# A change to a kernel

A Trainium2 kernel in raw Bass. Each change is traced through the code before it is run; then its result is given, and at the end why.

## The inputs

From the reference program:

~~~python
D_MODEL = 1024
BATCH = 1
SEQ = 1024
DEPTH = 1
ATTN_HEADS = 4
HEAD_DIM = 64
V_DIM = 2 * HEAD_DIM
ATTN_WIDTH = ATTN_HEADS * V_DIM
QK_WIDTH = ATTN_HEADS * 2 * HEAD_DIM
POOL_WINDOWS = (2, 4, 8, 16)
POOL_GROUPS = len(POOL_WINDOWS)
POOL_GROUP_DIM = 128
POOL_WIDTH = POOL_GROUPS * POOL_GROUP_DIM
N_BRANCHES = 2
GATE_WIDTH = N_BRANCHES * D_MODEL
IN_COLS = 2 * QK_WIDTH + ATTN_WIDTH + POOL_WIDTH + GATE_WIDTH
D_FF = 4 * D_MODEL
BLOCK_Q = 128
EPS = 1e-6
NEG_BIG = -1e30
kernel_name = "hybrid_diffattn_pool_gated_block"
_drawn_inputs = setup_inputs
def setup_inputs(seed: int = 0) -> dict:
    key = jax.random.key(seed)
    ks = jax.random.split(key, 20)
    f = jnp.float32
    nrm = lambda k, shape, s: jax.random.normal(k, shape, f) * s
    return {
        "x": jax.random.normal(ks[0], (BATCH, SEQ, D_MODEL), f),
        "norm1_g": 1.0 + nrm(ks[1], (DEPTH, D_MODEL), 0.1),
        "w_in": nrm(ks[2], (DEPTH, D_MODEL, IN_COLS), D_MODEL ** -0.5),
        "b_gate": nrm(ks[3], (DEPTH, GATE_WIDTH), 0.1),
        "q_norm_g": 1.0 + nrm(ks[4], (DEPTH, HEAD_DIM), 0.1),
        "k_norm_g": 1.0 + nrm(ks[5], (DEPTH, HEAD_DIM), 0.1),
        "lam_params": nrm(ks[6], (DEPTH, 4, HEAD_DIM), 0.1),
        "subln_g": 1.0 + nrm(ks[7], (DEPTH, V_DIM), 0.1),
        "pool_w": nrm(ks[8], (DEPTH, POOL_GROUPS, POOL_GROUP_DIM, POOL_GROUP_DIM), POOL_GROUP_DIM ** -0.5),
        "pool_scale": 1.0 + nrm(ks[9], (DEPTH, POOL_WIDTH), 0.1),
        "w_up_attn": nrm(ks[10], (DEPTH, ATTN_WIDTH, D_MODEL), ATTN_WIDTH ** -0.5),
        "w_up_pool": nrm(ks[11], (DEPTH, POOL_WIDTH, D_MODEL), POOL_WIDTH ** -0.5),
        "w_o": nrm(ks[12], (DEPTH, D_MODEL, D_MODEL), D_MODEL ** -0.5),
        "norm2_g": 1.0 + nrm(ks[13], (DEPTH, D_MODEL), 0.1),
        "w_mlp_in": nrm(ks[14], (DEPTH, D_MODEL, D_FF), D_MODEL ** -0.5),
        "w_mlp_out": nrm(ks[15], (DEPTH, D_FF, D_MODEL), D_FF ** -0.5),
    }
def setup_inputs(seed=0):
    import zlib
    import numpy as np
    out = dict(_drawn_inputs(seed))
    spreads = {}
    factors = {}
    for name, (base, spread) in spreads.items():
        noise = np.random.default_rng([zlib.crc32(name.encode()), seed]).standard_normal(out[name].shape)
        drawn = base * np.exp(spread * noise) if base else spread * noise
        out[name] = __import__('jax').numpy.asarray(drawn.astype(out[name].dtype))
    for name, factor in factors.items():
        out[name] = (out[name] * factor).astype(out[name].dtype)
    return out
~~~

## The kernel

This version passes the check below. Parts that the changes do not touch are left out, as marked.

~~~python
from contextlib import ExitStack
import concourse.bass as bass
from concourse import mybir
F32 = mybir.dt.float32
F32R = mybir.dt.float32r
ALU = mybir.AluOpType
ACT = mybir.ActivationFunctionType
AX = mybir.AxisListType
P = 128
KB = 1024
def trunk_layer(nc, x, norm1_g, w_in, b_gate, q_norm_g, k_norm_g, lam_params, subln_g,
                pool_w, pool_scale, w_up_attn, w_up_pool, w_o, norm2_g, w_mlp_in, w_mlp_out, v_and_high, x_low,
                g1_cols, vec_cols, y):
    _, SEQ, D = x.shape
    HEAD = q_norm_g.shape[1]
    VDIM = subln_g.shape[1]
    HEADS = w_up_attn.shape[1] // VDIM
# ... lines 18 to 23 left out
    T = SEQ // P
    KD = D // P
    HT = SEQ // 2
# ... lines 27 to 32 left out
    HALVES = (slice(0, HT), slice(HT, SEQ))
    ALL = slice(None)
# ... lines 35 to 42 left out
    with ExitStack() as ctx:
        BASE = 1152
        arena_used = []
        def at(name, kb, shape, dt=F32):
            off = BASE + int(kb * KB)
            size = 4
            for n in shape[1:]:
                size *= n
            arena_used.append(off + size)
            return nc.alloc_sbuf_tensor_at(name, shape, dt, offset=off)
        def both(name, kb, shape, apart):
            return (at(name + "_hi", kb, shape, F32R), at(name + "_lo", kb + apart, shape, F32R))
        featT = both("featT", 0, [P, KD, SEQ], 32)
# ... lines 56 to 83 left out
        mergedT = at("mergedT", 32, [P, KD, SEQ])
        LOW, HIGH = slice(0, HT), slice(HT, SEQ)
        GP = 2 * D // (2 * P)
        QG4 = KD // 2
        TOP, BOTTOM = slice(0, QG4), slice(QG4, KD)
# ... lines 89 to 110 left out
        OUTS = 2 * KD
        QK, QN = KD // 2, T // 2
        PAIRS = FF // (2 * P)
        QUARTERS = PAIRS // 4
# ... lines 115 to 127 stand in the diff
        pair_f = [at(f"pair_f{i}", kb + 16, [P, 7, QK, P]) for i, kb in enumerate((160, 64))]
        c11, c21, c22, c12 = (at(f"c{n}", kb, [P, HT]) for n, kb in ((11, 208), (21, 210), (22, 212), (12, 214)))
        u_tile = [at(f"u_tile{i}", 144 + 2 * i, [P, HT]) for i in range(4)]
# ... lines 131 to 141 stand in the diff
        o22_lo = at("o22_lo", 208, [P, 4, HT], F32R)
        p7_acc = at("p7_acc", 208, [P, QN, HT])
        o_t3, o_t2, o_t4 = (at(f"o_t{n}", kb, [P, 4, HT]) for n, kb in ((3, 72), (2, 80), (4, 88)))
        o_t3_lo, o_t2_lo, o_t4_lo = (at(f"o_t{n}_lo", kb, [P, 4, HT], F32R) for n, kb in ((3, 72), (2, 80), (4, 88)))
        u_store = nc.dram_tensor("u_store", [7, PAIRS, P, HT], F32, kind="Internal").ap()
# ... lines 147 to 149 left out
        res_store = nc.dram_tensor("res_store", [KD, P, SEQ], F32, kind="Internal").ap()
# ... lines 151 to 185 left out
        bank = ctx.enter_context(nc.psum_tensor("bank", [P, 8, 512], F32))
        POOLED, PROJ, TB, OUT = 4, 5, 6, 7
# ... lines 188 to 191 left out
        raw_in = [sem(f"raw_in{i}") for i in range(4)]
        block_in = [sem(f"block_in{i}") for i in range(8)]
# ... lines 194 to 200 stand in the diff
        u_out = [sem(f"u_out{i}") for i in range(7)]
        acc_in = [sem(f"acc_in{i}") for i in range(2)]
        s_in = [sem(f"s_in{i}") for i in range(3)]
        vec_in, y_out = sem("vec_in"), sem("y_out")
        zeroed, const_ready = sem("zeroed"), sem("const_ready")
# ... lines 206 to 233 left out
        wo_left = sem("wo_left")
# ... lines 235 to 238 left out
        t_f, t_hi, t_ready, p_done, first_copied, up_sum, relu_done, u_ready, s_ready = (sem(n) for n in (
# ... lines 240 to 242 left out
        def wait(eng, s, value):
            if not isinstance(value, int) or value > 0:
                eng.wait_ge(s, value)
# ... lines 246 to 377 left out
        def out_half(n):
            return 1 if n < KD else 0
# ... lines 380 to 401 stand in the diff
            return pair_raw[p if p < 2 else 2 + p % 2]
        def b_quarter(p, q):
            return pair_place(p)[(slice(None),) + QUARTER[q]]
        def wo_leaves(eng, p, i):
            left = i // 2 + 1
            if left == 4:
                eng.wait_ge(wo_full, OUTS - 1 + p)
            else:
                eng.wait_ge(wo_left, 3 * p + left)
        def turn(p, i):
# ... lines 412 to 419 stand in the diff
        DOWN = 7 * QUARTERS
        LAST_S = DOWN - 1
        LAST_PARTS = [(t, HALVES[0]) for t in range(QN - 1)] + [(QN - 1, slice(i * HT // 2, (i + 1) * HT // 2))
                                                                for i in range(2)]
        def last_bank(i):
            return 4 + i if i < QN else QN - 1
# ... lines 426 to 437 left out
        def _(sp):
# ... lines 439 to 616 left out
            def load_res(n):
                d = out_tile_of(n)
                src = v_and_high[d][:, HT:] if n < KD else x_low[d]
                sp.dma_start(res[n % 3][:], src).then_inc(res_in[n % 3], 16)
# ... lines 621 to 626 stand in the diff
            load_gate_a(4)
# ... lines 628 to 650 left out
            load_wo(7)
# ... lines 652 to 665 stand in the diff
                sp.dma_start(u_store[q, p], tile[:]).then_inc(u_out[q], 16)
            def load_s(n):
                c, q = divmod(n, 7)
                sp.wait_ge(u_out[q], 16 * 4 * (c + 1))
                wait(sp, d_tile, 4 * (n - 2))
                sp.dma_start(s_raw[n % 3][:], u_store[q, 4 * c:4 * c + 4].rearrange("q p c -> p q c")).then_inc(s_in[n % 3], 16)
            def load_acc(half):
                for d in range(KD):
                    sp.dma_start(acc[:, d, HALVES[half]], res_store[d][:, HALVES[half]]).then_inc(acc_in[half], 16)
            def load_o(c, b):
                rows = mlp_out_v[:, 8 * c:8 * c + 8, :].rearrange("p (q two) c -> p two q c", two=2)
                sp.dma_start(o_raw[c % 2][b][:], rows[:, b // 2, :, HALVES[b % 2]]).then_inc(o_in[c % 2][b], 16)
            for p in range(PAIRS):
# ... lines 679 to 684 stand in the diff
                if p == PAIRS - 1:
                    sp.wait_ge(p_done, turn(p, P1))
                    load_s(1)
                    sp.wait_ge(p_done, turn(p, P6))
                    load_o(0, 1)
                    sp.wait_ge(p_done, turn(p, P2))
# ... lines 691 to 704 stand in the diff
                sp.wait_ge(u_ready, 4 * p + 3)
                store_u(D4, p, u_tile[2])
                for i, q in enumerate((D7, D5, D6)):
# ... lines 708 to 745 left out
        def _(pool):
# ... lines 747 to 779 left out
            for half in range(2):
# ... lines 781 to 787 left out
                pool.tensor_tensor(diagonals[:], ident[:].unsqueeze(1).to_broadcast([P, 4, P]),
                                   x_rstd[:, four].unsqueeze(2).to_broadcast([P, 4, P]), ALU.mult).then_inc(diag_ready, 1)
            qk_inverse(0)
            qk_inverse(1)
            for g in range(ALL_ROWS):
                if rows_at(g, SUM_LAG):
                    output_scale((g - SUM_LAG) % 4, g - SUM_LAG)
                if g < ROWS and g % 2 == 0 and 2 <= g // 2 + 1 < STEPS:
# ... lines 796 to 816 stand in the diff
                pool.tensor_tensor(p7_acc[:, t, :], p7_acc[:, t, :], shared[:, t, :], ALU.add).then_inc(folded, 1)
                pool.tensor_tensor(acc[:, QN + t, LOW], acc[:, QN + t, LOW], shared[:, t, :], ALU.add).then_inc(folded, 1)
            for i, first in ((D4, 0), (D5, QN)):
                for t in range(QN):
# ... lines 821 to 825 left out
        def _(act):
# ... lines 827 to 1143 left out
            def gain(n):
                d = out_tile_of(n)
                z = (z_low, z_high)[out_half(n)]
                act.wait_ge(res_ready, n + 1)
                nc.scalar.activation(z[:, d % QK, d // QK], res[n % 3][:], ACT.Copy,
# ... lines 1149 to 1169 stand in the diff
                    if second:
                        act.wait_ge(wo_full, OUTS)
                    else:
                        act.wait_ge(wo_left, 5)
                    nc.scalar.activation(featT[0][:, QK * second + 2 * i:QK * second + 2 * i + 2, LOW], z_low[:, two, second],
                                         ACT.Copy).then_inc(side_hi2, 1)
            def t_split_hi(p, i):
                par = p % 2
                src = (pair_f[par][:, P5], pair_f[par][:, P4], b_quarter(p, 0), pair_f[par][:, P6], b_quarter(p, 2),
                       pair_f[par][:, P7], b_quarter(p, 3))[i]
                act.wait_ge(pair_in[par], 16 * (p // 2 + 1))
                if i in (P5, P6, P4, P7):
                    act.wait_ge(t_f, 4 * p + {P5: 1, P6: 2, P4: 3, P7: 4}[i])
                if p > 1:
                    act.wait_ge(p_done, turn(p - 2, i))
                else:
                    wo_leaves(act, p, i)
                nc.scalar.activation(pair_hi[par][:, i], src, ACT.Copy).then_inc(t_hi, 1)
            for n in range(KD):
# ... lines 1189 to 1194 stand in the diff
                    for i in (P5, P4, P1):
# ... lines 1196 to 1212 stand in the diff
            def relu_square(p, i):
                c = (c11, c21, c22, c12)[i]
# ... lines 1215 to 1224 left out
            def down_hi(n):
# ... lines 1226 to 1233 left out
                nc.scalar.activation(o_hi[n % 3][:], o_source(n)[:], ACT.Copy).then_inc(d_hi, 1)
                if n == 1:
                    act.wait_ge(p_done, turn(PAIRS - 1, P2))
                act.wait_ge(s_in[n % 3], 16 * (n // 3 + 1))
                if n == LAST_S:
                    act.wait_ge(s_scaled, 1)
                nc.scalar.activation(s_hi[n % 3][:], s_raw[n % 3][:], ACT.Copy).then_inc(d_hi, 1)
# ... lines 1241 to 1256 stand in the diff
                    t_split_hi(p + 1, 6)
                else:
# ... lines 1259 to 1265 left out
        def _(dve):
# ... lines 1267 to 1634 left out
            for p in range(GP):
                more = p + 1 < GP
# ... lines 1637 to 1699 left out
            merged_lo(last, HIGH, last + 1)
# ... lines 1701 to 1703 left out
            def add_res(n):
# ... lines 1705 to 1735 stand in the diff
                    dve.wait_ge(side_hi2, SIDE_HI[("a11", "a12")[second], i])
                    nc.vector.tensor_tensor(featT[1][:, places, LOW], z_low[:, 2 * i:2 * i + 2, second],
                                            featT[0][:, places, LOW], ALU.subtract).then_inc(side_lo2, 1)
            def token_mean(half):
                dve.wait_ge(squares_full, 2 - half)
                if half == 1:
# ... lines 1742 to 1749 stand in the diff
                b11, b12, b21, b22 = (b_quarter(p, q) for q in range(4))
                f = pair_f[par]
                out = (P5, P6, P4, P7)[k]
# ... lines 1753 to 1765 left out
            def t_split_lo(p, i):
                par = p % 2
                f = pair_f[par]
                src = (f[:, P5], f[:, P4], b_quarter(p, 0), f[:, P6], b_quarter(p, 2), f[:, P7], b_quarter(p, 3))[i]
                dve.wait_ge(t_hi, turn(p, i))
                nc.vector.tensor_tensor(pair_lo[par][:, i], src, pair_hi[par][:, i], ALU.subtract).then_inc(t_ready, 1)
# ... lines 1772 to 1799 left out
            def down_lo_o(n):
# ... lines 1801 to 1809 left out
                nc.vector.tensor_tensor(o_low(n)[:], o_source(n)[:], o_hi[n % 3][:], ALU.subtract).then_inc(d_lo, 1)
            def down_lo_s(n):
                dve.wait_ge(d_hi, 2 * n + 2)
# ... lines 1813 to 1871 stand in the diff
                if not more:
                    down_lo_o(0)
                    down_lo_s(0)
                def up_add(i, out, psum, other):
                    nc.vector.tensor_tensor(out[:], psum, other[:], ALU.add).then_inc(up_sum, 1)
# ... lines 1877 to 1883 stand in the diff
                up_add(1, c21, p6, c11)
                dve.wait_ge(up_sum, 7 * p + 1)
                if p == 0:
                    dve.wait_ge(squares_full, 1)
# ... lines 1888 to 1898 stand in the diff
                up_add(5, c21, p4, c22)
                dve.wait_ge(up_sum, 7 * p + 5)
# ... lines 1901 to 1906 stand in the diff
            u_sums(PAIRS - 1)
            o_sums(0, (1,))
            def down_add(n, t):
                c, i = divmod(n, 7)
                src = bank[:, 4 * (n % 2) + t, :]
                c11_t, c12_t = acc[:, t, LOW], acc[:, QN + t, LOW]
                c21_t, c22_t = acc[:, t, HIGH], acc[:, QN + t, HIGH]
                v, p7 = shared[:, t, :], p7_acc[:, t, :]
                dve.wait_ge(d_tile, 4 * n + t + 1)
                wait(dve, d_added, 4 * (n - 1) + t + 1)
# ... lines 1917 to 1926 stand in the diff
                    nc.vector.tensor_tensor(c11_t, c11_t, src, ALU.add)
                if i == D5:
                    if c == QUARTERS - 1:
                        dve.wait_ge(folded, 2 * t + 2)
                    nc.vector.tensor_tensor(c12_t, c12_t, src, ALU.add)
                dst = (v, c12_t, p7, v, c21_t, c22_t, c11_t)[i]
                nc.vector.tensor_tensor(dst, dst, src, ALU.add).then_inc(d_added, 1)
# ... lines 1934 to 1939 left out
            def out_scale(tile, half, ready, n):
                dve.wait_ge(inverse_ready, 2)
                dve.wait_ge(ready, n)
                part = acc[:, tile, HALVES[half]]
# ... lines 1944 to 1951 left out
            for n in range(DOWN - 1):
# ... lines 1953 to 1977 left out
                if n == DOWN - 2:
# ... lines 1979 to 1986 stand in the diff
                if n == D7:
# ... lines 1988 to 1994 stand in the diff
                if t % 2 == 1:
# ... lines 1996 to 1999 left out
        def _(pe):
            def passes(out, pairs, start=True, stop=True, onto=False):
                steps = [(a, b) for (ah, al), (bh, bl) in pairs for a, b in ((ah, bh), (al, bh), (ah, bl))]
                for i, (a, b) in enumerate(steps):
                    mm = nc.tensor.matmul(out, a, b, start=start and i == 0, stop=stop and i == len(steps) - 1,
                                          skip_group_check=onto)
                return mm
            def cut(pair, *idx):
                return (pair[0][idx], pair[1][idx])
            def wblock(i, n=8):
                return (k4(slots[i][0], n), k4(slots[i][1], n))
            def project(n, k):
# ... lines 2012 to 2020 left out
                mm = passes(bank[:, qk_bank(n), :], [(cut(featT, ALL, k, slice(t * P, (t + 1) * P)), w)],
# ... lines 2022 to 2024 left out
            def pool_project(b, k):
# ... lines 2026 to 2033 left out
                mm = passes(bank[:, POOLED, :], [(cut(w, ALL, k), cut(featT, ALL, k, HALVES[i]))],
# ... lines 2035 to 2045 left out
            def qk_transpose(n):
# ... lines 2047 to 2049 left out
                for i in range(4):
                    mm = nc.tensor.transpose(bank[:, TB, i * P:(i + 1) * P], qk_row[n % 2][:, i * P:(i + 1) * P], ident[:])
                mm.then_inc(tb_full, 1)
            def weights_transpose(u, c):
# ... lines 2054 to 2056 left out
                for k in range(n):
                    mm = nc.tensor.transpose(bank[:, TB, k * P:(k + 1) * P],
                                             w_tok[u % 2][:, (4 * c + k) * P:(4 * c + k + 1) * P], ident[:])
                mm.then_inc(tb_full, 1)
            def first_product(n, step):
                pair, turn = divmod(n, 4)
# ... lines 2063 to 2072 left out
                mm = passes(bank[:, first_bank(p), :], [(cut(w, ALL, k), cut(featT, ALL, k, LOW))],
# ... lines 2074 to 2076 left out
            def scores(u):
# ... lines 2078 to 2085 left out
                key = cut(kT, ALL, j)
                last_u = u - 1 if t >= 4 or t == j == 0 else u - 2
                wait(pe, exp_ready, 2 * last_u + 2)
                for p0 in range(0, n, 512):
                    p1 = min(n, p0 + 512)
                    for i in range(3):
                        for c in range(2):
# ... lines 2093 to 2095 left out
                            mm = nc.tensor.matmul(bank[:, 2 * c + p0 // 512 if t >= 4 else 2 * j + c, 0:p1 - p0], a, b,
# ... lines 2097 to 2196 left out
            def up_projection(u, d, i, tile, src, waits):
# ... lines 2198 to 2202 left out
                for n, k in enumerate(order):
                    if waits:
                        pe.wait_ge(mix_split, 2 * n + 2)
                    mm = passes(bank[:, ring_bank(MIXER0 + tile), :], [(cut(w, ALL, k, cols), feature(src, k, HALVES[i]))],
# ... lines 2207 to 2246 left out
            def out_projection(n):
# ... lines 2248 to 2251 left out
                for k in range(KD):
# ... lines 2253 to 2260 left out
                    mm = passes(bank[:, n % 4, :], [(cut(w, ALL, k % 2, slice(d % 4 * P, (d % 4 + 1) * P)),
                                                     cut(featT, ALL, k, HALVES[half]))], start=k == 0, stop=k == KD - 1)
                    if n >= OUTS - 2 and k in (1, 3, 5):
                        mm.then_inc(wo_left, 1)
# ... lines 2265 to 2281 stand in the diff
                m = 7 * p + i
                if p == 0:
                    pe.wait_ge(side_lo2, LEFT_READY[i])
                pe.wait_ge(t_ready, turn(p, i))
                if p == 0 and i < 4:
# ... lines 2287 to 2293 stand in the diff
                    if last_i == P1:
                        pe.wait_ge(first_copied, last_p + 1)
                    else:
                        pe.wait_ge(up_sum, 7 * last_p + SUM_FREES[last_i])
                right = (pair_hi[p % 2][:, i], pair_lo[p % 2][:, i])
# ... lines 2299 to 2308 stand in the diff
                    pe.wait_ge(up_sum, 7 * (PAIRS - 1) + SUM_FREES[P5])
                    pe.wait_ge(first_copied, PAIRS)
                if n == 1:
                    pe.wait_ge(up_sum, 7 * PAIRS)
                right = (o_hi[n % 3], o_low(n))
# ... lines 2314 to 2366 left out
~~~

## The check

Each version is built for the chip and then run in the instruction-level simulator with its race detector on. The run must end, and the outputs must be finite and agree with the reference within bounds. A version can fail by a data race, a semaphore race, a deadlock, NaN or inf, wrong values, a read of memory that it has not written, or a refusal by the build. The simulator fills memory that was never written with NaN and refuses most reads of bytes that still belong to an earlier tile. The race detector takes semaphore waits and drains, with what follows from them, as order. Queue order serves between TensorE's matmuls and transposes, except in the row-tile case below; on another engine it does not order a compute instruction's write after an earlier compute instruction's read, whatever the distance. It also counts as data races, when nothing orders them, two engines on one PSUM bank and 32-partition quadrant, reads included; two matmuls from different row tiles of one tiling mode into one bank and quadrant; and two Pool instructions in which different Q7 cores both read or both write the same 16 partitions, the cores being counted from each operand's start partition. A wait on an engine's compute instruction covers its earlier compute instructions. Most reads of SBUF or PSUM bytes last written under another tensor's name are refused, padding included.

## Change 1, to the kernel above

~~~diff
--- before.py
+++ after.py
@@ -115,13 +115,17 @@
         res = [at(f"res{i}", 208 + 2 * i, [P, HT]) for i in range(3)]
         square_sum = [at(f"square_sum{i}", kb, [P, HT]) for i, kb in enumerate((216, 214))]
         mean = [at(f"mean{i}", kb, [P, HT]) for i, kb in enumerate((216, 218.5))]
-        square_ones = at("square_ones", 218, [P, P])
+        square_ones = at("square_ones", 218, [P, P], F32R)
         z_low, z_high = (at(f"z_{n}", kb, [P, QK, 2, HT]) for n, kb in (("low", 192), ("high", 144)))
-        s1_f = mergedT[:, QK:KD, HIGH]
-        comb2_f, comb3_f, comb4_f = (at(f"comb{n}_f", kb, [P, QK, HT]) for n, kb in ((2, 104), (3, 120), (4, 136)))
-        comb2 = both("comb2", 96, [P, QK, HT], 8)
-        comb3 = both("comb3", 112, [P, QK, HT], 8)
-        comb4 = both("comb4", 128, [P, QK, HT], 8)
+        side1 = both("mlp_side1", 96, [P, QK, HT], 8)
+        side22 = both("mlp_side22", 112, [P, QK, HT], 8)
+        side4_mlp = both("mlp_side4", 128, [P, QK, HT], 8)
+        s1_f, s4_f = (at(f"s{n}_f", kb, [P, QK, HT]) for n, kb in ((1, 104), (4, 136)))
+        s2_f, s3_f = mergedT[:, 0:QK, HIGH], mergedT[:, QK:KD, HIGH]
+        square_hi = [at(f"square_hi{i}", kb, [P, HT], F32R) for i, kb in enumerate((78, 134))]
+        square_lo = [at(f"square_lo{i}", kb, [P, HT], F32R) for i, kb in enumerate((216, 214))]
+        scaled_res = [[at(f"scaled_res{i}_{j}", kb, [P, HT]) for j, kb in enumerate(places)]
+                      for i, places in enumerate(((78, 94), (174, 190)))]
         pair_raw = [at(f"pair_raw{i}", kb, [P, KD, 2 * P]) for i, kb in enumerate((144, 152, 192, 200))]
         pair_hi = [at(f"pair_hi{i}", kb, [P, 7, QK, P], F32R) for i, kb in enumerate((160, 64))]
         pair_lo = [at(f"pair_lo{i}", kb + 16, [P, 7, QK, P], F32R) for i, kb in enumerate((160, 64))]
@@ -131,11 +135,11 @@
         s_tile = [at(f"s_tile{i}", 152 + 2 * i, [P, HT]) for i in range(4)]
         acc = at("acc", 0, [P, KD, SEQ])
         shared = at("shared", 32, [P, QN, HT])
-        s_raw = [at(f"s_raw{i}", kb, [P, 4, HT]) for i, kb in enumerate((160, 40, 48))]
-        s_lo = [at(f"s_lo{i}", kb, [P, 4, HT], F32R) for i, kb in enumerate((160, 40, 48))]
-        s_hi = [at(f"s_hi{i}", kb, [P, 4, HT], F32R) for i, kb in enumerate((168, 56, 96))]
-        o_hi = [at(f"o_hi{i}", kb, [P, 4, HT], F32R) for i, kb in enumerate((176, 104, 112))]
-        O_PLACES = ((192, 64, 120, 200), (128, 136, 144, 152))
+        s_raw = [at(f"s_raw{i}", kb, [P, 4, HT]) for i, kb in enumerate((160, 96, 104))]
+        s_lo = [at(f"s_lo{i}", kb, [P, 4, HT], F32R) for i, kb in enumerate((160, 96, 104))]
+        s_hi = [at(f"s_hi{i}", kb, [P, 4, HT], F32R) for i, kb in enumerate((168, 112, 40))]
+        o_hi = [at(f"o_hi{i}", kb, [P, 4, HT], F32R) for i, kb in enumerate((176, 120, 56))]
+        O_PLACES = ((192, 64, 48, 200), (128, 136, 144, 152))
         o_raw = [[at(f"o_raw{i}_{j}", kb, [P, 4, HT]) for j, kb in enumerate(places)] for i, places in enumerate(O_PLACES)]
         o_lo = [[at(f"o_lo{i}_{j}", kb, [P, 4, HT], F32R) for j, kb in enumerate(places)] for i, places in enumerate(O_PLACES)]
         o11_lo = at("o11_lo", 184, [P, 4, HT], F32R)
@@ -194,7 +198,7 @@
         row_in = [sem(f"row_in{i}") for i in range(3)]
         wide_in = [sem(f"wide_in{i}") for i in range(4)]
         front_in, o_in = block_in, [block_in[0:4], block_in[4:8]]
-        res_in, x_in, gate_in = row_in, wide_in, wide_in
+        res_in, x_in, gate_in, plain_in = row_in, wide_in, wide_in, wide_in
         EARLY_BLOCKS, EARLY_WIDE = 2, 2
         res_out = [sem(f"res_out{i}") for i in range(3)]
         pair_in = [sem(f"pair_in{i}") for i in range(2)]
@@ -380,22 +384,24 @@
         def out_tile_of(n):
             return OUT_ORDER[n % KD]
         SIDE_SUM, SIDE_HI, SIDE_LO = {}, {}, {}
-        for n in range(KD, OUTS):
-            j, second = divmod(n - KD, 2)
-            for key in ([("s1", n - KD)] if n < KD + QK else []) + ([("s4", j)] if second else [("s3", j), ("s2", j)]):
-                SIDE_SUM[key] = len(SIDE_SUM) + 1
-            for key in ([("a22", n - KD), ("s1", n - KD)] if n < KD + QK else []) + (
-                    [("s4", j)] if second else [("s3", j), ("s2", j)]):
-                SIDE_HI[key] = len(SIDE_HI) + 1
-            if n == OUTS - 2:
-                SIDE_HI["a11", 0], SIDE_HI["a11", 1] = len(SIDE_HI) + 1, len(SIDE_HI) + 2
-        SIDE_HI["a12", 0], SIDE_HI["a12", 1] = len(SIDE_HI) + 1, len(SIDE_HI) + 2
         for j in range(QK):
-            for key in ("a22", "s1") + ((("s3", j // 2), ("s2", j // 2)) if j % 2 == 0 else (("s4", j // 2),)):
-                SIDE_LO[(key, j) if isinstance(key, str) else key] = len(SIDE_LO) + 1
-        for key in (("s3", 2), ("s2", 2), ("s4", 2), ("a11", 0), ("a11", 1), ("s2", 3), ("a12", 0), ("a12", 1), ("s3", 3),
-                    ("s4", 3)):
+            SIDE_SUM["s1", j] = len(SIDE_SUM) + 1
+            for key in ("a22", "s1"):
+                SIDE_HI[key, j] = len(SIDE_HI) + 1
+                SIDE_LO[key, j] = len(SIDE_LO) + 1
+        SIDE_HI["square", 1] = len(SIDE_HI) + 1
+        SIDE_LO["square", 1] = len(SIDE_LO) + 1
+        for j in range(QK):
+            for key in ("s3", "s2", "s4"):
+                SIDE_SUM[key, j] = len(SIDE_SUM) + 1
+        for key in [(n, j) for j in range(QK - 1) for n in ("s3", "s2", "s4")] + [
+                ("a11", 0), ("a11", 1), ("s3", 3), ("s2", 3), ("s4", 3), ("a12", 0), ("a12", 1), ("square", 0)]:
+            SIDE_HI[key] = len(SIDE_HI) + 1
+        for key in [(n, j) for j in range(QK - 1) for n in ("s3", "s2", "s4")] + [
+                ("a11", 0), ("a11", 1), ("s2", 3), ("a12", 0), ("a12", 1), ("s3", 3), ("s4", 3), ("square", 0)]:
             SIDE_LO[key] = len(SIDE_LO) + 1
+        def square_count(n):
+            return n if n < KD else n - 1
         QUARTER = ((slice(0, QK), slice(0, P)), (slice(0, QK), slice(P, 2 * P)),
                    (slice(QK, KD), slice(0, P)), (slice(QK, KD), slice(P, 2 * P)))
         def pair_place(p):
@@ -412,8 +418,9 @@
             return 7 * p + i + 1
         def product_bank(p, i):
             return (7 * p + i) % 8
-        SQUARES_BANK = (7, 5)
+        SQUARES_BANK = (1, 5)
         RES_LOADS = (6, 5, 5)
+        WIDE_LOADS = EARLY_WIDE + KD // 2
         P5, P4, P1, P6, P2, P7, P3 = range(7)
         D1, D3, D7, D6, D4, D5, D2 = range(7)
         SUM_FREES = {P5: 6, P4: 5, P6: 1, P2: 3, P7: 4, P3: 7}
@@ -621,6 +628,21 @@
             def store_res(n):
                 sp.wait_ge(res_ready, n + 1)
                 sp.dma_start(res_store[out_tile_of(n)][:, HALVES[out_half(n)]], res[n % 3][:]).then_inc(res_out[n % 3], 16)
+            def load_plain(g):
+                pair = g % 2
+                if g < 3:
+                    for i in range(3):
+                        sp.wait_ge(res_out[i], 16 * RES_LOADS[i])
+                    sp.wait_ge(mean_ready, 2)
+                else:
+                    sp.wait_ge(res_out[pair], 16 * (RES_LOADS[pair] + 2 * ((g - 1) // 2)))
+                for i in range(2):
+                    sp.dma_start(scaled_res[pair][i][:], res_store[g - 1][:, HALVES[i]]).then_inc(plain_in[2 * pair + i], 16)
+            def store_scaled(g):
+                pair = g % 2
+                for i in range(2):
+                    sp.wait_ge(scaled, 2 * g - 1 + i)
+                    sp.dma_start(res_store[g - 1][:, HALVES[i]], scaled_res[pair][i][:]).then_inc(res_out[pair], 16)
             def load_pair(p):
                 sp.dma_start(pair_place(p)[:], mlp_in_v[:, :, 2 * p * P:2 * (p + 1) * P]).then_inc(pair_in[p % 2], 16)
             load_wo(1)
@@ -652,14 +674,15 @@
             for n in range(OUTS):
                 store_res(n)
                 if 0 < n < OUTS - 2:
-                    sp.wait_ge(square_added, n)
+                    if n % KD == 1:
+                        sp.wait_ge(squared, n)
+                    else:
+                        sp.wait_ge(square_added, square_count(n - 1))
                     load_res(n + 2)
                 if n == OUTS - 4:
-                    sp.wait_ge(side_lo2, SIDE_LO["a22", 1])
                     sp.wait_ge(side_sum2, SIDE_SUM["s2", 1])
                     load_pair(0)
                 if n == OUTS - 2:
-                    sp.wait_ge(side_lo2, SIDE_LO["a22", 3])
                     sp.wait_ge(side_sum2, SIDE_SUM["s2", 3])
                     load_pair(1)
             def store_u(q, p, tile):
@@ -679,6 +702,8 @@
                 if p + 2 < PAIRS:
                     sp.wait_ge(t_ready, turn(p, P3))
                     load_pair(p + 2)
+                if 1 <= p - 2 <= KD:
+                    load_plain(p - 2)
                 if p == PAIRS - 2:
                     sp.wait_ge(t_ready, turn(p, P3))
                     load_o(0, 0)
@@ -691,14 +716,16 @@
                     load_s(2)
                 sp.wait_ge(u_ready, 4 * p + 1)
                 store_u(D1, p, u_tile[0])
+                if 1 <= p - 3 <= KD:
+                    store_scaled(p - 3)
                 if p == PAIRS - 2:
                     sp.wait_ge(p_done, turn(p, P3))
                     load_s(0)
                     sp.wait_ge(t_ready, 7 * PAIRS)
                     load_o(0, 3)
                 if p == PAIRS - 1:
-                    for i in range(3):
-                        sp.wait_ge(res_out[i], 16 * RES_LOADS[i])
+                    for i in range(2):
+                        sp.wait_ge(res_out[i], 16 * (RES_LOADS[i] + KD))
                     load_acc(0)
                     sp.wait_ge(p_done, turn(p, P7))
                     load_o(0, 2)
@@ -796,21 +823,7 @@
                     qk_inverse(g // 2 + 1)
             wide_sums(3, range(3))
             wide_sums(2, range(3))
-            pool.memset(square_ones[:], 1.0).then_inc(zeroed, 1)
-            for n in range(OUTS):
-                total = square_sum[out_half(n)]
-                pool.wait_ge(squared, n + 1)
-                if n % KD == 0:
-                    pool.tensor_copy(total[:], res[n % 3][:]).then_inc(square_added, 1)
-                else:
-                    pool.wait_ge(square_added, n)
-                    pool.tensor_tensor(total[:], total[:], res[n % 3][:], ALU.add).then_inc(square_added, 1)
-            pool.wait_ge(mean_ready, 2)
-            for half in range(2):
-                pool.wait_ge(acc_in[half], 16 * KD)
-                for d in (4, 5, 6, 7, 0, 1, 2, 3):
-                    part = acc[:, d, HALVES[half]]
-                    pool.tensor_tensor(part, part, mean[half][:], ALU.mult).then_inc(scaled, 1)
+            pool.memset(square_ones[:].bitcast(F32), 1.0).then_inc(zeroed, 1)
             last = 28 * (QUARTERS - 1)
             for t in range(QN):
                 pool.wait_ge(d_added, last + 4 * D6 + t + 1)
@@ -1149,21 +1162,24 @@
                                      scale=col[:, G2 + d:G2 + d + 1]).then_inc(z_ready, 1)
             def square(n):
                 act.wait_ge(res_out[n % 3], 16 * (n // 3 + 1))
-                nc.scalar.activation(res[n % 3][:], res[n % 3][:], ACT.Square).then_inc(squared, 1)
+                out = square_sum[out_half(n)] if n % KD == 0 else res[n % 3]
+                nc.scalar.activation(out[:], res[n % 3][:], ACT.Square).then_inc(squared, 1)
+            def square_high_part(half):
+                act.wait_ge(square_added, square_count((OUTS, KD)[half] - 1))
+                nc.scalar.activation(square_hi[half][:], square_sum[half][:], ACT.Copy).then_inc(side_hi2, 1)
             def bottom_hi(j):
-                if j == 0:
-                    act.wait_ge(wo_full, KD)
-                nc.scalar.activation(featT[0][:, j, HIGH], z_high[:, j, 1], ACT.Copy).then_inc(side_hi2, 1)
+                act.wait_ge(z_ready, 2 * j + 2)
+                nc.scalar.activation(side22[0][:, j], z_high[:, j, 1], ACT.Copy).then_inc(side_hi2, 1)
                 act.wait_ge(side_sum2, SIDE_SUM["s1", j])
-                nc.scalar.activation(featT[0][:, QK + j, HIGH], s1_f[:, j], ACT.Copy).then_inc(side_hi2, 1)
+                nc.scalar.activation(side1[0][:, j], s1_f[:, j], ACT.Copy).then_inc(side_hi2, 1)
             def difference_hi(j):
                 act.wait_ge(side_sum2, SIDE_SUM["s3", j])
-                nc.scalar.activation(comb3[0][:, j], comb3_f[:, j], ACT.Copy).then_inc(side_hi2, 1)
+                nc.scalar.activation(featT[0][:, QK + j, HIGH], s3_f[:, j], ACT.Copy).then_inc(side_hi2, 1)
                 act.wait_ge(side_sum2, SIDE_SUM["s2", j])
-                nc.scalar.activation(comb2[0][:, j], comb2_f[:, j], ACT.Copy).then_inc(side_hi2, 1)
+                nc.scalar.activation(featT[0][:, j, HIGH], s2_f[:, j], ACT.Copy).then_inc(side_hi2, 1)
             def fourth_hi(j):
                 act.wait_ge(side_sum2, SIDE_SUM["s4", j])
-                nc.scalar.activation(comb4[0][:, j], comb4_f[:, j], ACT.Copy).then_inc(side_hi2, 1)
+                nc.scalar.activation(side4_mlp[0][:, j], s4_f[:, j], ACT.Copy).then_inc(side_hi2, 1)
             def top_hi(second):
                 for i in range(2):
                     two = slice(2 * i, 2 * i + 2)
@@ -1189,6 +1205,8 @@
                 gain(n)
                 if n > 0:
                     square(n - 1)
+                if n % 2 == 1:
+                    bottom_hi(n // 2)
             for n in range(KD, OUTS):
                 j, second = divmod(n - KD, 2)
                 if n == OUTS - 2:
@@ -1196,17 +1214,18 @@
                         t_split_hi(0, i)
                 gain(n)
                 square(n - 1)
-                if n < KD + QK:
-                    bottom_hi(n - KD)
+                if n == KD:
+                    square_high_part(1)
+                if n == OUTS - 2:
+                    top_hi(0)
                 if second:
                     fourth_hi(j)
                 else:
                     difference_hi(j)
                 if n == OUTS - 2:
-                    top_hi(0)
                     t_split_hi(0, P6)
+            t_split_hi(0, P2)
             top_hi(1)
-            t_split_hi(0, P2)
             square(OUTS - 1)
             t_split_hi(0, P7)
             t_split_hi(0, P3)
@@ -1241,16 +1260,20 @@
             for p in range(PAIRS):
                 more = p + 1 < PAIRS
                 if more:
-                    for i in range(5):
+                    for i in range(2 if p == 0 else 5):
                         t_split_hi(p + 1, i)
                 else:
                     down_hi(0)
                 act.wait_ge(p_done, turn(p, P1))
                 if p == 0:
-                    act.wait_ge(square_added, OUTS)
+                    act.wait_ge(square_added, square_count(OUTS - 1))
                 else:
                     act.wait_ge(relu_done, 4 * (p - 1) + 1)
                 nc.scalar.activation(c11[:], bank[:, product_bank(p, P1), :], ACT.Copy).then_inc(first_copied, 1)
+                if p == 0:
+                    square_high_part(0)
+                    for i in range(2, 5):
+                        t_split_hi(p + 1, i)
                 relu_square(p, 0)
                 if more:
                     t_split_hi(p + 1, 5)
@@ -1705,31 +1728,40 @@
                 dve.wait_ge(res_in[n % 3], 16 * (n // 3 + 1))
                 dve.wait_ge(wo_full, n + 1)
                 nc.vector.tensor_tensor(res[n % 3][:], res[n % 3][:], bank[:, n % 4, :], ALU.add).then_inc(res_ready, 1)
+            def square_add(n):
+                total = square_sum[out_half(n)]
+                dve.wait_ge(squared, n + 1)
+                wait(dve, square_added, square_count(n - 1))
+                nc.vector.tensor_tensor(total[:], total[:], res[n % 3][:], ALU.add).then_inc(square_added, 1)
+            def square_low_part(half):
+                dve.wait_ge(side_hi2, SIDE_HI["square", half])
+                nc.vector.tensor_tensor(square_lo[half][:], square_sum[half][:], square_hi[half][:],
+                                        ALU.subtract).then_inc(side_lo2, 1)
             def bottom_sum(j):
-                dve.wait_ge(z_ready, KD)
+                dve.wait_ge(z_ready, 2 * j + 2)
                 nc.vector.tensor_tensor(s1_f[:, j], z_high[:, j, 0], z_high[:, j, 1], ALU.add).then_inc(side_sum2, 1)
             def bottom_lo(j):
                 dve.wait_ge(side_hi2, SIDE_HI["a22", j])
-                nc.vector.tensor_tensor(featT[1][:, j, HIGH], z_high[:, j, 1], featT[0][:, j, HIGH],
-                                        ALU.subtract).then_inc(side_lo2, 1)
+                nc.vector.tensor_tensor(side22[1][:, j], z_high[:, j, 1], side22[0][:, j], ALU.subtract).then_inc(side_lo2, 1)
                 dve.wait_ge(side_hi2, SIDE_HI["s1", j])
-                nc.vector.tensor_tensor(featT[1][:, QK + j, HIGH], s1_f[:, j], featT[0][:, QK + j, HIGH],
-                                        ALU.subtract).then_inc(side_lo2, 1)
+                nc.vector.tensor_tensor(side1[1][:, j], s1_f[:, j], side1[0][:, j], ALU.subtract).then_inc(side_lo2, 1)
             def difference_sums(j):
                 dve.wait_ge(z_ready, KD + 2 * j + 1)
-                nc.vector.tensor_tensor(comb3_f[:, j], z_low[:, j, 0], z_high[:, j, 0], ALU.subtract).then_inc(side_sum2, 1)
+                nc.vector.tensor_tensor(s3_f[:, j], z_low[:, j, 0], z_high[:, j, 0], ALU.subtract).then_inc(side_sum2, 1)
                 dve.wait_ge(side_sum2, SIDE_SUM["s3", j])
-                nc.vector.tensor_tensor(comb2_f[:, j], comb3_f[:, j], z_high[:, j, 1], ALU.subtract).then_inc(side_sum2, 1)
+                nc.vector.tensor_tensor(s2_f[:, j], s3_f[:, j], z_high[:, j, 1], ALU.subtract).then_inc(side_sum2, 1)
             def fourth_sum(j):
                 dve.wait_ge(z_ready, KD + 2 * j + 2)
                 dve.wait_ge(side_sum2, SIDE_SUM["s2", j])
-                nc.vector.tensor_tensor(comb4_f[:, j], z_low[:, j, 1], comb2_f[:, j], ALU.add).then_inc(side_sum2, 1)
-            def comb_lo(name, j):
-                pair, plain = {"s2": (comb2, comb2_f), "s3": (comb3, comb3_f), "s4": (comb4, comb4_f)}[name]
+                nc.vector.tensor_tensor(s4_f[:, j], z_low[:, j, 1], s2_f[:, j], ALU.add).then_inc(side_sum2, 1)
+            def side_part_lo(name, j):
+                hi, lo, plain = {"s2": (featT[0][:, j, HIGH], featT[1][:, j, HIGH], s2_f[:, j]),
+                                 "s3": (featT[0][:, QK + j, HIGH], featT[1][:, QK + j, HIGH], s3_f[:, j]),
+                                 "s4": (side4_mlp[0][:, j], side4_mlp[1][:, j], s4_f[:, j])}[name]
                 dve.wait_ge(side_hi2, SIDE_HI[name, j])
                 if name == "s2":
                     dve.wait_ge(side_sum2, SIDE_SUM["s4", j])
-                nc.vector.tensor_tensor(pair[1][:, j], plain[:, j], pair[0][:, j], ALU.subtract).then_inc(side_lo2, 1)
+                nc.vector.tensor_tensor(lo, plain, hi, ALU.subtract).then_inc(side_lo2, 1)
             def top_lo(second):
                 for i in range(2):
                     places = slice(QK * second + 2 * i, QK * second + 2 * i + 2)
@@ -1742,8 +1774,15 @@
                     dve.wait_ge(z_ready, OUTS)
                 nc.vector.tensor_scalar(mean[half][:], bank[:, SQUARES_BANK[half], :], 1.0 / D, EPS, ALU.mult,
                                         ALU.add).then_inc(mean_ready, 1)
+            def scale_res(g, i):
+                pair = g % 2
+                dve.wait_ge(mean_ready, 2)
+                dve.wait_ge(plain_in[2 * pair + i], 16 * (WIDE_LOADS + (g + 1) // 2))
+                nc.vector.tensor_tensor(scaled_res[pair][i][:], scaled_res[pair][i][:], mean[i][:], ALU.mult).then_inc(scaled, 1)
             def mean_inverse(half):
                 dve.wait_ge(scaled, 2 * KD)
+                for i in range(2):
+                    dve.wait_ge(res_out[i], 16 * (RES_LOADS[i] + KD))
                 nc.vector.reciprocal(mean[half][:], mean[half][:]).then_inc(inverse_ready, 1)
             def t_sum(p, k):
                 par = p % 2
@@ -1813,59 +1852,60 @@
                 nc.vector.tensor_tensor(s_lo[n % 3][:], s_raw[n % 3][:], s_hi[n % 3][:], ALU.subtract).then_inc(d_lo, 1)
             for n in range(KD):
                 add_res(n)
-            add_res(KD)
-            bottom_sum(0)
-            difference_sums(0)
-            add_res(KD + 1)
-            bottom_sum(1)
-            fourth_sum(0)
-            bottom_lo(0)
-            comb_lo("s3", 0)
-            comb_lo("s2", 0)
-            add_res(KD + 2)
-            bottom_sum(2)
-            difference_sums(1)
-            bottom_lo(1)
-            comb_lo("s4", 0)
-            add_res(KD + 3)
-            bottom_sum(3)
-            fourth_sum(1)
-            bottom_lo(2)
-            comb_lo("s3", 1)
-            comb_lo("s2", 1)
-            add_res(KD + 4)
-            difference_sums(2)
-            bottom_lo(3)
-            comb_lo("s4", 1)
-            add_res(KD + 5)
-            fourth_sum(2)
-            comb_lo("s3", 2)
-            comb_lo("s2", 2)
+                if n % 2 == 1:
+                    bottom_sum(n // 2)
+                elif n > 0:
+                    bottom_lo(n // 2 - 1)
+                if n > 1:
+                    square_add(n - 1)
+            for n in range(KD, OUTS - 2):
+                j, second = divmod(n - KD, 2)
+                add_res(n)
+                if second:
+                    fourth_sum(j)
+                    if j == 0:
+                        square_low_part(1)
+                    side_part_lo("s3", j)
+                    side_part_lo("s2", j)
+                else:
+                    difference_sums(j)
+                    if j == 0:
+                        bottom_lo(QK - 1)
+                    else:
+                        side_part_lo("s4", j - 1)
+                if n != KD + 1:
+                    square_add(n - 1)
             for k in range(4):
                 t_sum(0, k)
-            add_res(KD + 6)
-            difference_sums(3)
-            comb_lo("s4", 2)
-            for i in (P5, P4, P1):
-                t_split_lo(0, i)
+            add_res(OUTS - 2)
+            t_split_lo(0, P5)
+            t_split_lo(0, P4)
+            difference_sums(QK - 1)
+            side_part_lo("s4", QK - 2)
+            t_split_lo(0, P1)
             top_lo(0)
-            add_res(KD + 7)
+            square_add(OUTS - 3)
+            add_res(OUTS - 1)
             t_split_lo(0, P6)
-            fourth_sum(3)
-            comb_lo("s2", 3)
+            fourth_sum(QK - 1)
+            side_part_lo("s2", QK - 1)
+            t_split_lo(0, P2)
+            top_lo(1)
             token_mean(1)
-            top_lo(1)
-            t_split_lo(0, P2)
-            comb_lo("s3", 3)
+            side_part_lo("s3", QK - 1)
             t_split_lo(0, P7)
-            comb_lo("s4", 3)
+            side_part_lo("s4", QK - 1)
             t_split_lo(0, P3)
+            square_add(OUTS - 2)
+            square_add(OUTS - 1)
             for p in range(PAIRS):
                 more = p + 1 < PAIRS
                 p5, p4, p1, p6, p2, p7, p3 = (bank[:, product_bank(p, i), :] for i in range(7))
                 if more:
                     t_sums(p + 1)
-                    for i in range(5):
+                    if p == 2:
+                        token_mean(0)
+                    for i in range(2 if p == 0 else 5):
                         t_split_lo(p + 1, i)
                 if p > 0:
                     u_sums(p - 1)
@@ -1877,7 +1917,7 @@
                 dve.wait_ge(first_copied, p + 1)
                 dve.wait_ge(p_done, turn(p, P6))
                 if p == 0:
-                    dve.wait_ge(square_added, OUTS)
+                    dve.wait_ge(square_added, square_count(OUTS - 1))
                 else:
                     dve.wait_ge(relu_done, 4 * (p - 1) + 4)
                     dve.wait_ge(u_ready, 4 * (p - 1) + 4)
@@ -1888,11 +1928,14 @@
                 up_add(2, c12, p5, c21)
                 dve.wait_ge(p_done, turn(p, P2))
                 up_add(3, c11, p2, c11)
-                if more:
+                if more and p > 0:
                     t_split_lo(p + 1, 5)
                     t_split_lo(p + 1, 6)
-                if p == 0:
-                    token_mean(0)
+                if 1 <= p - 3 <= KD:
+                    scale_res(p - 3, 0)
+                    scale_res(p - 3, 1)
+                elif p - 3 > KD and p - KD - 4 < 2:
+                    mean_inverse(p - KD - 4)
                 dve.wait_ge(p_done, turn(p, P7))
                 up_add(4, c22, p7, c21)
                 dve.wait_ge(up_sum, 7 * p + 4)
@@ -1901,6 +1944,10 @@
                 up_add(6, c22, p5, c22)
                 dve.wait_ge(p_done, turn(p, P3))
                 up_add(7, c12, p3, c12)
+                if p == 0:
+                    for i in range(2, 7):
+                        t_split_lo(1, i)
+                    square_low_part(0)
             down_lo_s(1)
             o_sums(0, (0,))
             down_lo_o(1)
@@ -1917,10 +1964,10 @@
                 if c == 0 and i in (D1, D7):
                     nc.vector.tensor_copy(v if i == D1 else p7, src).then_inc(d_added, 1)
                     return
-                if n == D3:
-                    dve.wait_ge(scaled, t + 1)
-                if n in (D4, D5):
-                    dve.wait_ge(scaled, KD + QN * (n == D4) + t + 1)
+                if n == D3 and t == 0:
+                    dve.wait_ge(acc_in[0], 16 * KD)
+                if n == D4 and t == 0:
+                    dve.wait_ge(acc_in[1], 16 * KD)
                 if n == D6:
                     dve.wait_ge(v_moved, t + 1)
                 if i == D1:
@@ -1979,8 +2026,6 @@
                     for t in range(2, QN):
                         out_scale(t, 1, folded, 2 * QN + t + 1)
                         out_scale(QN + t, 0, d_added, 4 * n + t + 1)
-                if n in (DOWN - 15, DOWN - 14):
-                    mean_inverse(n - DOWN + 15)
                 if n == DOWN - 5:
                     for t in range(QN):
                         out_scale(t, 0, d_added, 4 * (DOWN - 7) + t + 1)
@@ -1988,7 +2033,6 @@
                     for t in range(QN):
                         c11_t = acc[:, t, LOW]
                         dve.wait_ge(d_added, t + 1)
-                        dve.wait_ge(scaled, QN + t + 1)
                         nc.vector.tensor_tensor(c11_t, c11_t, shared[:, t, :], ALU.add).then_inc(v_moved, 1)
             for t in range(QN):
                 out_scale(QN + t, 1, folded, 3 * QN + t + 1)
@@ -2265,17 +2309,20 @@
                 mm.then_inc(wo_full, 1)
             def token_squares(half):
                 pe.wait_ge(zeroed, 5)
-                pe.wait_ge(square_added, (OUTS, KD)[half])
-                nc.tensor.matmul(bank[:, SQUARES_BANK[half], :], square_ones[:], square_sum[half][:], start=True,
-                                 stop=True).then_inc(squares_full, 1)
+                pe.wait_ge(side_lo2, SIDE_LO["square", half])
+                if half == 0:
+                    pe.wait_ge(first_copied, 2)
+                for i, part in enumerate((square_hi, square_lo)):
+                    mm = nc.tensor.matmul(bank[:, SQUARES_BANK[half], :], square_ones[:], part[half][:], start=i == 0, stop=i == 1)
+                mm.then_inc(squares_full, 1)
             for n in range(OUTS):
                 if n == KD + 4:
                     token_squares(1)
                 out_projection(n)
             LO, HI = slice(0, HT), slice(HT, SEQ)
             K1, K2 = slice(0, QK), slice(QK, KD)
-            LEFT = (cut(featT, ALL, K2, HI), cut(featT, ALL, K1, HI), cut(featT, ALL, K1, LO), comb2,
-                    cut(featT, ALL, K2, LO), comb3, comb4)
+            LEFT = (side1, side22, cut(featT, ALL, K1, LO), cut(featT, ALL, K1, HI), cut(featT, ALL, K2, LO),
+                    cut(featT, ALL, K2, HI), side4_mlp)
             LEFT_READY = [SIDE_LO[key] for key in (("s1", 3), ("a22", 3), ("a11", 1), ("s2", 3), ("a12", 1), ("s3", 3),
                                                    ("s4", 3))]
             def product(p, i):
@@ -2287,7 +2334,7 @@
                     pe.wait_ge(res_ready, OUTS - 3 + i)
                 elif p == 0 and i == P7:
                     pe.wait_ge(mean_ready, 1)
-                elif p == 1 and i == P5:
+                elif (p, i) == (2, P6):
                     pe.wait_ge(mean_ready, 2)
                 elif m > 7:
                     last_p, last_i = divmod(m - 8, 7)
@@ -2299,10 +2346,10 @@
                 passes(bank[:, product_bank(p, i), :],
                        [(cut(right, ALL, k), (LEFT[i][0][:, k, :], LEFT[i][1][:, k, :])) for k in range(QK)]).then_inc(p_done, 1)
             for p in range(PAIRS):
+                if p == 2:
+                    token_squares(0)
                 for i in range(7):
                     product(p, i)
-                    if (p, i) == (0, P2):
-                        token_squares(0)
             def down_product(n):
                 pe.wait_ge(d_lo, 2 * n + 2)
                 if n == 0:
~~~

### Trace

1. Hunks in order, with KD=8, QK=4, OUTS=16, PAIRS=16, HT=512.
- Buffers: `square_ones` becomes F32R. New are `side1` (96–112 KiB), `side22` (112–128), `side4_mlp` (128–144), `square_hi` (78, 134), `square_lo` (216, 214) and `scaled_res` (78, 94, 174, 190). `s2_f` and `s3_f` alias `mergedT` HIGH.
- `s_raw`, `s_hi`, `o_hi`, `O_PLACES` move.
- `plain_in` reuses `wide_in`.
- SIDE tables rebuilt; `square_count`.
- `SQUARES_BANK` (1, 5); `WIDE_LOADS`=6.
- SP: `load_plain`, `store_scaled`, new `load_res` waits, two `side_lo2` waits dropped, final `res_out` wait.
- Pool: square sums and scaling removed, memset through a bitcast.
- ACT: `square`, `square_high_part`, new destinations, `top_hi(0)` moved, p=0 reordered.
- DVE: `square_add`, `square_low_part`, `scale_res`, new schedule, `acc_in` waits in `down_add`.
- PE: two-matmul `token_squares`, `LEFT`, the `mean_ready` wait.

2. Do the SIDE tables match issue order? ACT increments `side_hi2`: a22, s1 for j=0..3 (1–8), square 1 at n=8 (9), s3, s2, s4 for j=0..2 (10–18), a11 (19, 20), s3, s2, s4 for j=3 (21–23), a12 (24, 25), square 0 (26). DVE increments `side_lo2`: `bottom_lo` at n=2, 4, 6, 8 (1–8), square 1 at n=9 (9), s3, s2, s4 (10–18), a11, s2, a12, s3, s4, square 0. Both equal the tables, as does `side_sum2`: s1 four times, then s3, s2, s4.

3. `square_add` runs for n=1..7 and 9..15, 14 increments, and `square_count(15)`=14. `load_res(n+2)` overwrites `res[(n-1)%3]`. At n=1 it waits `squared`≥1 (`square(0)`), at n=2 `square_added`≥1, at n=9 `squared`≥9 (`square(8)`), at n=13 `square_added`≥11 (`square_add(12)`). Each value names the last reader. `square_high_part(1)` needs 7, which DVE gives at n=8 after `bottom_lo(3)`, whose `side_hi2`≥8 is already posted; no cycle forms.

4. Aliases. The s2 subtraction reads `s3_f[:, j]`, and `side_part_lo("s3", j)` later overwrites those bytes; `fourth_sum(j)` stands between with its wait on `SIDE_SUM["s2", j]`. `difference_sums(0)` writes `mergedT` HIGH after `add_res(8)` waited `wo_full`≥9, past the last HIGH projection. `square_hi[1]` (134–136) is `side4_mlp[0][:, 3]`. `fourth_hi(3)` follows `gain(15)`, `res_ready`≥16, `wo_full`≥16, behind both its readers. `mean[0]` overwrites `square_lo[0]` after `squares_full`≥2. The earlier tenants of 96–128 and 174/190 are in lines left out.

5. Dropped waits before `load_pair`. `pair_raw[0]` covers `z_high[:, 0:2]`. `side_sum2`≥`SIDE_SUM["s2", 1]` comes from DVE at n=10, later than `bottom_lo(1)` at n=4, which itself waited on ACT's `bottom_hi(1)`. Pair 1 is covered the same way by `difference_sums(3)` after `bottom_lo(3)`.

6. The move of `top_hi(0)`. `difference_sums(j)` waits `z_ready`≥`KD + 2*j + 1` for `z_low[:, j, 0]`, so `gain(14)` writes `z_low[:, 3, 0]` and posts 15. `top_hi(0)` at i=1 has `two`=2:4 and reads `z_low[:, 2:4, 0]`. Its body is printed whole, and its only wait is `act.wait_ge(wo_left, 5)`.
The old ACT order at n=14 was `gain(14)`, `square(13)`, `difference_hi(3)`, `top_hi(0)`. There `difference_hi(3)` waited `SIDE_SUM["s3", 3]`, which follows `z_ready`≥15, so the read was ordered.
The new order is `gain(14)`, `square(13)`, `top_hi(0)`, `difference_hi(3)`. Does either remaining wait follow from the completion of `gain(14)`?
- `square(13)` waits `res_out[1]`≥80, from `store_res(13)`, from `res_ready`≥14. That chain does not pass through `gain(14)`.
- `wo_left`≥5 comes from `out_projection(15)` at k=3, which reads weights and `featT`. Its own waits are left out; no printed line ties it to `z_ready`.
The i=0 copy is covered, since `fourth_hi(2)` at n=13 followed `z_ready`≥14. `top_hi(1)` is covered by `fourth_hi(3)`, `z_ready`≥16.

7. Does the ACT queue order this write and read? The Trainium skill, "PSUM — Partial Sum Buffer", calls the ScalarE queue strict FIFO, but names only an update attached to the producing instruction as a completion signal. The Trainium skill, "VectorE: DVE Perf Modes", reports stale same-engine reads without a semaphore and says the compiler treats such a read as needing one; it also notes that one intervening VectorE op removed the effect in measurement. Two ACT instructions lie between here. The check, however, grants queue order between TensorE's matmuls and transposes, except in the row-tile case, and otherwise counts waits and drains. `bottom_hi` has the same pattern (`gain`, `square`, read of `z`) and carries `act.wait_ge(z_ready, 2 * j + 2)`; `top_hi(0)` has no such line. The write by `gain(14)` and the read at i=1 are left unordered.

8. Bank 1. Products m=1, 9, 17 use it. m=9 is (1, P1), read by the `c11` copy, and `token_squares(0)` waits `first_copied`≥2. m=17 is (2, P6) and waits `mean_ready`≥2. `square_low_part(0)` ends DVE's p=0 trip and needs `side_hi2`≥26, posted after ACT's first `c11` copy. `token_mean(0)` at p=2 comes ahead of the wait on `turn(2, P6)`, so both sides advance.

9. Scaling through `res_store`. g=1 loads at p=3 after `res_out`≥96/80/80 and `mean_ready`≥2, and waits `plain_in[2]`≥112. g=2 reuses 78 KiB after the same `mean_ready` wait, which follows PE's read of `square_hi[0]`. g=3 waits `res_out[1]`≥112, both stores of g=1. g=8 waits `res_out[0]`≥16·12=192, the stores of g=2, 4, 6. The final values are 224 and 208, reached after `store_scaled(8)` at p=11; `mean_inverse` runs at p=12 and 13. `scaled` ends at 16. The six earlier loads per `wide_in` are in lines left out.

10. Waits lost with the scaling in the Pool block: `acc_in[0]`, `acc_in[1]`, `mean_ready`. `down_add` waits `acc_in[0]` at n=1 (D3), before the `c11_t` add at n=2, and `acc_in[1]` at n=4, the first HIGH use. Moved tiles: `s_raw[1]` lies on `side1` hi (P5) and is loaded after P1; `s_raw[2]` on `side1` lo is loaded after P2; `o_raw[0][2]` at 48 lies on `featT` lo k=4, 5 (P2, P7) and is loaded after P7. The waits for `o_hi` and `load_acc(1)` are left out.

11. Operands. Both `token_squares` matmuls take F32R on each side, 512 columns into one bank, `start` on the first only. `square_ones` is written under its own name through an F32 view. Whether the build accepts that as a float32r input, the Trainium skill does not say, so this stays open.

12. Weighing. Counts, banks and the scaling chain close on printed lines. The bitcast memset would be met first, at the build, but no printed line shows a refusal. The read of `z_low[:, 3, 0]` in `top_hi(0)` lost its only printed ordering and is unordered whatever the schedule, unless an unseen PE wait or same-engine leniency covers it. The version is expected to fail with a data race on `z_low` at n=14.

Verdict before the run: it fails with a data race (chance of passing: 17 in 100).

### Result

The version failed with a data race.

~~~text
RaceCondition: Single-core race (core 0)
READ(z_low_202) without proper synchronization with prior op WRITE(z_low_202) which is Activation instruction #555, but this READ is only synchronized with Activation instructions through #550.
Prior Instruction I-3038 : ACT Activation wait:S[res_ready]>=15 out=[dt.float32@z_low_202_set+3072:[[4096, 128], [1, 512]]] in=[dt.float32@res2_196_set:[[512, 128], [1, 512]], 0, dt.float32@col_294_set+26:[[31, 128], [1, 1]], 0] func=ActivationFunctionType.Copy  update:S[z_ready]++1
Current Instruction I-3044 : ACT Activation wait:S[wo_left]>=5 out=[dt.float32r@featT_hi_49_set+2048:[[8192, 128], [1024, 2], [1, 512]]] in=[dt.float32@z_low_202_set+2048:[[4096, 128], [1024, 2], [1, 512]], 0, 1, 0] func=ActivationFunctionType.Copy  update:S[side_hi2]++1
~~~

## Trying a fix

Steps 6 and 7 found this fault: write I-3038 is `gain(14)`, posting `z_ready` 15, and read I-3044 is `top_hi(0)` at i=1, holding only `wo_left`≥5. The read needs `z_ready`≥15; stating it inside `top_hi`, 16 for the second half, frees both calls from their neighbours.

~~~diff
--- before.py
+++ after.py
@@ -1182,4 +1182,5 @@
                 nc.scalar.activation(side4_mlp[0][:, j], s4_f[:, j], ACT.Copy).then_inc(side_hi2, 1)
             def top_hi(second):
+                act.wait_ge(z_ready, OUTS - 1 + second)
                 for i in range(2):
                     two = slice(2 * i, 2 * i + 2)
~~~

`top_hi(0)` now waits for 15, posted by `gain(14)` two instructions earlier, and `top_hi(1)` waits for 16, posted before it, so no cycle forms and no uncounted increment precedes either wait. No buffer or count changes. The risk left is a second fault behind the first, in the tiles moved for the down projection or in `scaled_res`, whose earlier tenants are partly unseen. The printed counts close, so a pass is more likely than not. Chance of passing: 77 in 100.

The patched version passed the check.

The run confirms that the added wait removes the reported race and that no second fault lay behind it in the check; the patched version was not run on a chip. The patch cures the fault. It orders slightly more than the race needs: the i=0 copy reads nothing that `gain(14)` writes, yet now waits for it. The wait could stand between the two copies instead. For `top_hi(1)` the wait adds no order, since `fourth_hi(3)` already covers it.

## Why change 1 failed

The deciding rule is the check's: on ScalarE, order comes from waits and drains, not from the queue. Before the change, `difference_hi(3)` stood ahead of `top_hi(0)`, and its wait on `SIDE_SUM["s3", 3]` carried the completion of `gain(14)`.

Harm on a chip is unsettled: the VectorE page cited in step 7 reports stale same-engine reads, but also that one intervening VectorE op removed them; here two ACT instructions intervene.

The trace in hindsight. The trace's verdict was right. Step 6 decided it, and step 7 supplied the rule. One clause of step 7 is too narrow: the PSUM page also accepts an increment on a drain instruction as a completion signal; no drain stands between `gain(14)` and `top_hi(0)` in the printed lines, so the step's conclusion holds. Step 6 left open whether unseen PE waits behind `wo_left` cover the write; the message shows that they do not. Step 11's doubt over the bitcast memset is settled for the build, as the patched version keeps it and passed. Steps 4, 9 and 10 rested in part on left-out lines (earlier tenants, `wide_in` loads, waits for moved tiles); the patched version keeps all of those unchanged.

To carry over. When an instruction is moved earlier on its engine, list the waits it jumps over and check whether one of them was the only chain to an earlier access that it must follow, an access on the same engine included. Between two TensorE matmuls or transposes the check accepts queue order, except for matmuls from different row tiles of one tiling mode into one bank and quadrant.
